# A change to a kernel

A Trainium2 kernel in Tile. Each change is traced through the code before it is run; then its result is given, and at the end why.

## The inputs

From the reference program:

~~~python
D_MODEL = 1024
BATCH = 1
SEQ = 1024
DEPTH = 1
D_PLE = 256
D_FF = 2816
NH_M = 4
DV_M = D_MODEL // 8
DK_M = DV_M // 2
CHUNK_M = 64
CONV_W = 4
NH_F = 8
DH_F = D_MODEL // 16
Q_BLOCK = 128
D_MIX = NH_M * DV_M + NH_F * DH_F
IN_SIZES = (2 * NH_M * DK_M, NH_M * DV_M, NH_M * DV_M, 2 * NH_M,
            NH_F * DH_F, NH_F * DH_F, NH_F * DH_F, NH_F)
N_IN = sum(IN_SIZES)
EPS = 1e-6
MLSTM_F_BIAS = 3.0
FOX_F_BIAS = 2.0
kernel_name = "hymba_mlstm_fox_macaron"
_drawn_inputs = setup_inputs
def setup_inputs(seed: int = 0) -> dict:
    key = jax.random.key(seed)
    ks = jax.random.split(key, 24)
    f32 = jnp.float32
    def nrm(k, shape, fan_in):
        return jax.random.normal(k, shape, f32) * fan_in ** -0.5
    def gain(k, n):
        return 1.0 + 0.02 * jax.random.normal(k, (DEPTH, n), f32)
    b_gates = jnp.concatenate(
        [0.1 * jax.random.normal(ks[9], (DEPTH, NH_M), f32),
         MLSTM_F_BIAS + 0.1 * jax.random.normal(ks[10], (DEPTH, NH_M), f32)], axis=-1)
    return {
        "x": jax.random.normal(ks[0], (BATCH, SEQ, D_MODEL), f32),
        "p": jax.random.normal(ks[1], (DEPTH, BATCH, SEQ, D_PLE), f32),
        "ffn1_norm": gain(ks[2], D_MODEL),
        "ffn1_w_gate": nrm(ks[3], (DEPTH, D_MODEL, D_FF), D_MODEL),
        "ffn1_w_up": nrm(ks[4], (DEPTH, D_MODEL, D_FF), D_MODEL),
        "ffn1_w_down": nrm(ks[5], (DEPTH, D_FF, D_MODEL), D_FF),
        "mix_norm": gain(ks[6], D_MODEL),
        "w_in": nrm(ks[7], (DEPTH, D_MODEL, N_IN), D_MODEL),
        "conv_qk": nrm(ks[8], (DEPTH, CONV_W, 2 * NH_M * DK_M), CONV_W),
        "b_mlstm_gates": b_gates,
        "b_fox_f": FOX_F_BIAS + 0.1 * jax.random.normal(ks[11], (DEPTH, NH_F), f32),
        "mlstm_out_norm": gain(ks[12], NH_M * DV_M),
        "fox_out_norm": gain(ks[13], NH_F * DH_F),
        "w_out": nrm(ks[14], (DEPTH, D_MIX, D_MODEL), D_MIX),
        "ffn2_norm": gain(ks[15], D_MODEL),
        "ffn2_w_gate": nrm(ks[16], (DEPTH, D_MODEL, D_FF), D_MODEL),
        "ffn2_w_up": nrm(ks[17], (DEPTH, D_MODEL, D_FF), D_MODEL),
        "ffn2_w_down": nrm(ks[18], (DEPTH, D_FF, D_MODEL), D_FF),
        "ple_gate_norm": gain(ks[19], D_MODEL),
        "w_ple_gate": nrm(ks[20], (DEPTH, D_MODEL, D_MODEL), D_MODEL),
        "w_ple_proj": nrm(ks[21], (DEPTH, D_PLE, D_MODEL), D_PLE),
        "ple_proj_norm": gain(ks[22], D_MODEL),
        "final_norm": 1.0 + 0.02 * jax.random.normal(ks[23], (D_MODEL,), f32),
    }
def setup_inputs(seed=0):
    import zlib
    import numpy as np
    out = dict(_drawn_inputs(seed))
    spreads = {}
    factors = {'ffn1_norm': 5.541,
     'mix_norm': 2.888,
     'mlstm_out_norm': 58.832,
     'fox_out_norm': 35.842,
     'ffn2_norm': 8.0,
     'ple_gate_norm': 64.0,
     'ple_proj_norm': 60.92,
     'final_norm': 8.47}
    for name, (base, spread) in spreads.items():
        noise = np.random.default_rng([zlib.crc32(name.encode()), seed]).standard_normal(out[name].shape)
        drawn = base * np.exp(spread * noise) if base else spread * noise
        out[name] = __import__('jax').numpy.asarray(drawn.astype(out[name].dtype))
    for name, factor in factors.items():
        out[name] = (out[name] * factor).astype(out[name].dtype)
    return out
~~~

## The kernel

This version passes the check below. Parts that the changes do not touch are left out, as marked.

~~~python
from contextlib import ExitStack
import concourse.bass as bass
import concourse.tile as tile
from concourse import mybir
from concourse._compat import with_exitstack
from concourse.masks import make_identity
F32 = mybir.dt.float32
F32R = mybir.dt.float32r
AF = mybir.ActivationFunctionType
ALU = mybir.AluOpType
AX = mybir.AxisListType
PSUM = bass.MemoryType.PSUM
P = 128
S = 1024
D = 1024
DFF = 2816
DPLE = 256
NT = S // P
FILL=[(0,0),(0,0),(0,0),(3,0),(3,0),(4,1),(2,2),(2,3)]
KT = D // P
EPS = 1e-6
class Net:
    def __init__(self, ctx, tc):
        self.tc = tc
        self.nc = nc = tc.nc
        pool = lambda name, **kw: ctx.enter_context(tc.tile_pool(reuse_waits="tile", name=name, **kw))
        self.cp = pool("cp", bufs=1)
        self.dp = pool("dp", bufs=1, space=bass.MemoryType.DRAM)
        self.rp = pool("rp", bufs=4)
        self.wp = pool("wp", bufs=4)
        self.xp = pool("xp", bufs=4)
        self.sp = pool("sp", bufs=4)
        self.ps = pool("ps", bufs=2, space=PSUM)
        self.ident = self.cp.tile([P, P], F32, tag="ident", name="ident")
        make_identity(nc, self.ident)
        self.mhalf = self.cp.tile([P, 8], F32, tag="mhalf", name="mhalf")
        nc.vector.memset(self.mhalf, -0.5)
        self.hD = self.dp.tile([P, NT, D], F32, tag="hD", name="hD")
        self.yD = self.dp.tile([P, KT, 2, S], F32, tag="yD", name="yD")
        self.tD = self.dp.tile([P, 3, 4, 512], F32, tag="tD", name="tD")
        self.xnD = self.dp.tile([P, 4, D], F32, tag="xnD", name="xnD")
        self.ppD = self.dp.tile([P, NT, D], F32, tag="ppD", name="ppD")
        self.hidD = self.dp.tile([P, DFF // P, S], F32, tag="hidD", name="hidD")
        self.crow = self.dp.tile([8, 4, S], F32, tag="crow", name="crow")
    def raw_cols(self, w, c0):
        r = self.rp.tile([P, KT, P], F32, tag="raw", name="raw")
        self.nc.sync.dma_start(out=r, in_=w[:, c0:c0 + P].rearrange("(k p) n -> p k n", p=P))
        return r
    def raw_rows(self, w, r0):
        r = self.rp.tile([P, D], F32, tag="raw", name="raw")
        self.nc.sync.dma_start(out=r, in_=w[r0:r0 + P, :])
        return r
    def split(self, raw, pool=None, tag="w"):
        pool = pool or self.wp
        shape = list(raw.shape)
        hi = pool.tile(shape, F32R, tag=tag + "hi", name=tag + "hi")
        lo = pool.tile(shape, F32R, tag=tag + "lo", name=tag + "lo")
        self.split_from(hi, lo, raw)
        return hi, lo
    def split2(self, raw):
        return [self.split(raw[:, 4 * j:4 * j + 4, :]) for j in range(2)]
    def row_bcast(self, row, name):
        t = self.rp.tile([P, row.shape[-1]], F32, tag="raw", name=name)
        self.nc.sync.dma_start(out=t, in_=row.partition_broadcast(P))
        return t
    def acc(self, name="acc"):
        return self.ps.tile([P, 512], F32, tag="acc", name=name, bufs=1)
    def tr(self, name="tr"):
        return self.ps.tile([P, 4, P], F32, tag="tr", name=name, bufs=2)
    def mm3(self, out, ahi, alo, bhi, blo, first, last):
        mm = self.nc.tensor.matmul
        mm(out, ahi, bhi, start=first, stop=False)
        mm(out, ahi, blo, start=False, stop=False)
        mm(out, alo, bhi, start=False, stop=last)
    def split_from(self, hi, lo, src):
        self.nc.scalar.copy(out=hi, in_=src)
        self.nc.vector.tensor_tensor(out=lo, in0=src, in1=hi.bitcast(F32), op=ALU.subtract)
    def rsqrt(self, v):
        r = self.sp.tile(list(v.shape), F32, tag=f"r{v.shape[-1]}", name="r")
        self.nc.gpsimd.tensor_tensor(out=r, in0=v, in1=self.mhalf[:, :v.shape[-1]], op=ALU.pow)
        return r
    def norm_rows(self, src, gain, dst):
        nc = self.nc
        ss = self.sp.tile([P, 1], F32, tag="ss", name="ss")
        nc.scalar.activation(out=dst, in_=src, func=AF.Square, accum_out=ss)
        v = self.sp.tile([P, 1], F32, tag="v", name="v")
        nc.vector.tensor_scalar(out=v, in0=ss, scalar1=1.0 / D, scalar2=EPS, op0=ALU.mult, op1=ALU.add)
        nc.vector.scalar_tensor_tensor(out=dst, in0=src, scalar=self.rsqrt(v), in1=gain, op0=ALU.mult, op1=ALU.mult)
    def xunit(self):
        return tuple(self.xp.tile([P, 4, 512], F32R, tag=t, name=t) for t in ("xhi", "xlo"))
    def new_xt(self):
        return [[self.xunit() for _ in range(2)] for _ in range(2)]
    def normer(self, src, gain, dst, pool=None, lag=2):
# ... lines 94 to 96 left out
        def transposes(i, xn):
            for b, (hi, lo) in enumerate(dst(i)):
                pt = self.tr()
                for j in range(4):
                    k = 4 * b + j
                    nc.tensor.transpose(pt[:, j, :], xn[:, k * P:(k + 1) * P], self.ident)
                self.split_from(hi, lo, pt)
        def step(i):
            if i is not None:
                xn = pool.tile([P, D], F32, tag="raw", name="xn")
                self.norm_rows(src(i), gain, xn)
                queue.append((i, xn))
            while queue and (i is None or len(queue) > lag):
                transposes(*queue.pop(0))
        def rows(i):
            xn = pool.tile([P, D], F32, tag="raw", name="xn")
            self.norm_rows(src(i), gain, xn)
            queue.append((i, xn))
        step.rows = rows
        step.next = lambda: transposes(*queue.pop(0))
        return step
    def into(self, xt):
        def dst(i):
            c = (i % 4) * P
            return [[t[:, :, c:c + P] for t in u] for u in xt[i // 4]]
        return dst
    def wino_put(self, B, name, rows, i):
        if "ps" in B:
            pt = B["ps"].tile([P, 512], F32, tag="pp", name="pt", bufs=5).rearrange("p (a b) -> p a b", a=4)
        else:
            pt = self.tr()
        for j in range(4):
            self.nc.tensor.transpose(pt[:, j, :], rows[:, j * P:(j + 1) * P], self.ident)
        c = (i % 4) * P
        hi, lo = B[name]
        self.split_from(hi[:, :, c:c + P], lo[:, :, c:c + P], pt)
    def wino_normer(self, src, gain, B, rows, bufs):
        nc = self.nc
        queue, kept = [], []
        def step(i):
            if i < 4 and bufs[2]:
                xn = rows.tile([P, D], F32, tag="xk", name="xn", bufs=bufs[2])
                kept.append(xn)
            else:
                xn = rows.tile([P, D], F32, tag="xn", name="xn", bufs=bufs[0])
# ... lines 142 to 147 left out
            elif i >= 4:
                o = self.rp.tile([P, D], F32, tag="raw", name="xo")
# ... lines 150 to 153 left out
        def finish():
            i, xn, o = queue.pop(0)
            a, b = xn[:, 0:512], xn[:, 512:1024]
            if i < 4:
                self.wino_put(B, "B11", a, i)
                self.wino_put(B, "B21", b, i)
                return
            oa, ob = o[:, 0:512], o[:, 512:1024]
            sub = lambda d, x, y, e=nc.vector: e.tensor_tensor(out=d, in0=x, in1=y, op=ALU.subtract)
            t3 = rows.tile([P, 512], F32, tag="t3", name="t3", bufs=bufs[1])
            self.wino_put(B, "B22", b, i)
            sub(t3, b, a, nc.gpsimd)
            sub(a, a, oa)
            self.wino_put(B, "T1", a, i)
            sub(oa, b, a)
            sub(ob, ob, oa, nc.gpsimd)
            for n, t in enumerate((oa, t3, ob)):
                nc.sync.dma_start(out=self.tD[:, n, i - 4, :], in_=t)
        step.last = finish
        return step
    def wino_rest(self, B, name):
        hi, lo = B[name]
        pts = []
        for i in range(4):
            pts.append(B["ps"].tile([P, 512], F32, tag="pp", name="pt", bufs=5).rearrange("p (a b) -> p a b", a=4))
            for j in range(4):
                self.nc.tensor.transpose(pts[i][:, j, :], lo[:, i, j * P:(j + 1) * P].bitcast(F32), self.ident)
        for i, pt in enumerate(pts):
            self.split_from(hi[:, :, i * P:i * P + P], lo[:, :, i * P:i * P + P], pt)
    def swiglu(self, B, w_gate, w_up, pools):
        nc = self.nc
        ops = []
        def pair(m, which, s):
            w = (w_gate, w_up)[which]
            st = {}
            def blk(t, k):
                if t not in st:
                    st[t] = self.raw_cols(w, (m + (t == "b")) * P)
                return st[t][:, 4 * k:4 * k + 4, :]
            def comb(name, x, y, op):
                st[name] = pools["tmp"].tile([P, 4, P], F32, tag="S", name=name, bufs=3)
                nc.vector.tensor_tensor(out=st[name], in0=x(), in1=y(), op=op)
                return st[name]
            a0 = "a0" if m == 0 else "a"
            A11, A12, A21, A22 = (lambda: blk("a", 0)), (lambda: blk("a", 1)), (lambda: blk("b", 0)), (lambda: blk("b", 1))
            S1 = lambda: comb("S1", A21, A22, ALU.add)
            S2 = lambda: comb("S2", lambda: st["S1"], A11, ALU.subtract)
            S3 = lambda: comb("S3", A11, A21, ALU.subtract)
            def S4():
                S2()
                return comb("S4", A12, lambda: st["S2"], ALU.subtract)
            def S2_again():
                if m:
                    return st["S2"]
                S1()
                return S2()
            t2k = lambda name, tag, bufs=2: pools["tmp"].tile([P, 512], F32, tag=tag, name=name, bufs=bufs)
            add = lambda d, x, y: nc.vector.tensor_tensor(out=d, in0=x, in1=y, op=ALU.add)
            def slot(r, c):
                if which == 1:
                    return t2k("t", "u" if c else "t")
                if c not in s:
                    s[c] = pools["tmp"].tile([P, 2, 512], F32, tag="s", name="s")
                s[r, c] = s[c][:, r, :]
                return s[r, c]
            def out(r, c, x, y, t):
                add(t, x, y)
                if which == 0:
                    nc.scalar.activation(out=t, in_=t, func=AF.Silu)
                    return
                nc.vector.tensor_tensor(out=t, in0=t, in1=s[r, c], op=ALU.mult)
                nc.sync.dma_start(out=self.hidD[:, m + r, c * 512:c * 512 + 512], in_=t)
# ... lines 226 to 245 left out
            def op(n, left, right):
                def prep():
                    st[n] = self.split(left())
                def run():
                    acc = pools["ps"].tile([P, 512], F32, tag="pp", name="pp", bufs=5)
                    (ah, al), (bh, bl) = st[n], B[right]
                    for k in range(4):
                        self.mm3(acc, ah[:, k, :], al[:, k, :], bh[:, k, :], bl[:, k, :], k == 0, k == 3)
                    after(n, acc)
                return prep, run
            return [op(1, lambda: blk(a0, 0), "B11"), op(2, lambda: blk(a0, 1), "B21"), op(5, S1, "T1"), op(3, S4, "B22"),
                    op(6, S2_again, "T2"), op(7, S3, "T3"), op(4, A22, "T4")]
        for m in range(0, DFF // P, 2):
# ... lines 259 to 261 left out
        early, ahead = 4, 2
        done = ran = 0
        def prep(n):
            nonlocal done
            while done < min(n, len(ops)):
                ops[done][0]()
                done += 1
        def products(hi=len(ops)):
            nonlocal ran
            while ran < hi:
                if ran >= early:
                    prep(ran + 1 + ahead)
                ops[ran][1]()
                ran += 1
        return lambda: prep(early), products
    def down(self, h, w_down, after=None):
        nc, tc = self.nc, self.tc
        with tc.tile_pool(reuse_waits="tile", name="dn", bufs=4, side="right") as dn, \
                tc.tile_pool(reuse_waits="tile", name="dps", bufs=1, space=PSUM) as ps:
            def load(m):
                hid = self.rp.tile([P, S], F32, tag="raw", name="hid")
# ... lines 283 to 286 left out
                else:
                    u = tuple(dn.tile([P, 4, 512], F32R, tag=t, name=t) for t in ("uhi", "ulo"))
# ... lines 289 to 295 left out
            for m in range(0, DFF // P, 2):
                cur, nxt = nxt, []
                for i in range(NT):
# ... lines 299 to 301 left out
                    for nh in range(2):
                        cs = slice(nh * 512, nh * 512 + 512)
                        acc = ps.tile([P, 512], F32, tag="dn", name="dn", bufs=5)
# ... lines 305 to 310 left out
    def ffn(self, h, gain, w_gate, w_up, w_down, norms, after, bufs, early=False):
        B = {n: self.xunit() for n in ("B11", "B21", "B22", "T1")}
        pools = {}
        prepare, products = self.swiglu(B, w_gate, w_up, pools)
        with ExitStack() as ctx:
            pool = lambda name, on=ctx, **kw: on.enter_context(self.tc.tile_pool(reuse_waits="tile", name=name, **kw))
            def working():
                pools["tmp"] = pool("ft", bufs=2)
                B["ps"] = pools["ps"] = pool("fps", bufs=1, space=PSUM)
            with ExitStack() as rows:
                step = self.wino_normer(lambda i: h[:, i, :], gain, B, pool("nr", rows, bufs=1, side="right"), bufs)
                if early:
                    working()
# ... lines 324 to 330 left out
            for n in ("T2", "T3", "T4"):
                B[n] = tuple(xb.tile([P, 4, 512], F32R, tag=n + t, name=n + t) for t in ("hi", "lo"))
# ... lines 333 to 338 left out
    def ple_rows(self, p, w_proj, ps):
        nc = self.nc
        with self.tc.tile_pool(reuse_waits="tile", name="pe", bufs=1, side="right") as pe:
            def rows(i):
                pt = self.tr()
                for k in range(2):
                    nc.tensor.transpose(pt[:, k, :], pr[i // 4][:, i % 4, k * P:(k + 1) * P], self.ident)
                ph, pl = (pe.tile([P, 2, P], F32R, tag=n, name=n, bufs=2) for n in ("ph", "pl"))
                self.split_from(ph, pl, pt[:, 0:2])
                return ph, pl
            pr = [self.rp.tile([P, NT // 2, DPLE], F32, tag="raw", name="pr") for _ in range(2)]
# ... lines 350 to 356 left out
            for i in range(NT):
# ... lines 358 to 360 left out
                o = self.rp.tile([P, D], F32, tag="raw", name="pp")
                for nh in range(2):
                    cs = slice(nh * 512, nh * 512 + 512)
                    acc = ps.tile([P, 512], F32, tag="pp", name="pp", bufs=5)
# ... lines 365 to 369 left out
                    yield
def weave(main, fill, frac):
    a = b = 0.0
    live = True
    for cost in main:
        if cost is None:
            b += next(fill, 0.0)
            continue
        a += cost
        while live and b < frac * a:
            cost = next(fill, -1)
            if cost is None:
                break
            live = cost != -1
            b += cost
    for cost in fill:
        assert cost is not None
def proj_stream(N, w, xt, jobs, bank=None):
    def get(j):
        c = jobs[j][0]
        return N.split2(N.raw_cols(w, c) if isinstance(c, int) else c())
    nxt = get(0)
    for j, (_, sink, ready) in enumerate(jobs):
        cur = nxt
        while ready is not None and not ready():
            yield None
        for half in range(2):
            acc = bank() if bank else N.acc("pj")
            for k in range(KT):
                (hi, lo), (xh, xl), j4 = cur[k // 4], xt[half][k // 4], k % 4
                N.mm3(acc, hi[:, j4, :], lo[:, j4, :], xh[:, j4, :], xl[:, j4, :], k == 0, k == KT - 1)
                yield 0.65
            if half == 0 and j + 1 < len(jobs):
                nxt = get(j + 1)
            sink(half, acc)
def run_all(gen):
    for _ in gen:
        pass
C_MQK, C_MV, C_MO, C_MIF, C_FQ, C_FK, C_FV, C_FF = 0, 512, 1024, 1536, 1544, 2056, 2568, 3080
NCH = 8
BIG = -(2.0 ** 100)
class Mix:
    def __init__(self, N, a):
        self.N, self.tc, self.nc = N, N.tc, N.nc
        self.a = a
        self.w = a["w_in"][0]
    def consts(self, pool):
        nc, N = self.nc, self.N
        self.ident_r = pool.tile([P, P], F32R, tag="ident_r", name="ident_r")
        nc.vector.tensor_copy(out=self.ident_r, in_=N.ident)
        m = N.rp.tile([P, P], F32, tag="raw", name="mask")
        nc.vector.memset(m, 0.0)
        nc.gpsimd.affine_select(out=m, in_=m, pattern=[[-1, P]], compare_op=ALU.is_ge, fill=BIG, base=0,
                                channel_multiplier=1)
        self.mask_r = pool.tile([P, P], F32R, tag="mask_r", name="mask_r")
        nc.vector.tensor_copy(out=self.mask_r, in_=m)
        rows = N.rp.tile([24, P], F32, tag="raw", name="prow")
# ... lines 427 to 431 left out
        self.cols = pool.tile([P, 24], F32, tag="pcol", name="pcol")
        nc.vector.tensor_copy(out=self.cols, in_=pt[:, 0, :24])
    def gate_weights(self):
        nc, N = self.nc, self.N
        raw = N.rp.tile([P, KT, P], F32, tag="raw", name="raw_g")
        nc.vector.memset(raw, 0.0)
        wv = self.w.rearrange("(k p) n -> p k n", p=P)
        nc.sync.dma_start(out=raw[:, :, 0:4], in_=wv[:, :, C_MIF:C_MIF + 4])
        nc.sync.dma_start(out=raw[:, :, 32:36], in_=wv[:, :, C_MIF + 4:C_MIF + 8])
        nc.sync.dma_start(out=raw[:, :, 64:72], in_=wv[:, :, C_FF:C_FF + 8])
        return raw
    def gates(self, xt, keep, gp, bank):
        nc, N = self.nc, self.N
        if True:
            t = lambda name, dt=F32, shape=(P, S): gp.tile(list(shape), dt, tag=name, name=name)
# ... lines 447 to 452 left out
            G = t("G")
            def sink(half, acc):
                nc.scalar.activation(out=G[:, half * 512:half * 512 + 512], in_=acc, func=AF.Identity, bias=bias)
            run_all(proj_stream(N, self.w, xt, [(self.gate_weights, sink, None)], bank))
            yield 0.0
            A = t("A")
# ... lines 459 to 467 left out
            B = t("A")
# ... lines 469 to 471 left out
            z = slice(0, 4)
            ch3 = lambda x: x.rearrange("p (c l) -> p c l", l=P)[z]
            lf0, b0, m = t("T1"), t("T2"), t("T3")
            nc.scalar.copy(out=lf0[z], in_=lf[32:36])
# ... lines 476 to 486 left out
            self.R = keep.tile([36, S], F32R, tag="R", name="R")
            self.RW = keep.tile([36, S], F32R, tag="RW", name="RW")
# ... lines 489 to 498 left out
            X = t("X")
# ... lines 500 to 506 left out
            self.tok = keep.tile([P, NCH, 3, 4], F32, tag="tok", name="tok")
# ... lines 508 to 535 left out
            for row in (0, 32):
                nc.gpsimd.affine_select(out=s32[row:row + 4, 0:4, :], in_=s32[row:row + 4, 0:4, :], pattern=[[-1, 4], [0, P]],
                                        compare_op=ALU.not_equal, fill=1.0, base=0, channel_multiplier=1)
                nc.gpsimd.affine_select(out=s32[row:row + 4, 4:6, :].rearrange("p a (b c) -> p a b c", b=2),
                                        in_=s32[row:row + 4, 4:6, :].rearrange("p a (b c) -> p a b c", b=2),
                                        pattern=[[-2, 2], [-1, 2], [0, 64]],
                                        compare_op=ALU.not_equal, fill=1.0, base=0, channel_multiplier=1)
            self.sel = keep.tile([36, 6, P], F32R, tag="sel", name="sel")
            nc.vector.tensor_copy(out=self.sel, in_=s32)
    def mlstm(self, xt, keep):
        nc, N = self.nc, self.N
        with ExitStack() as ctx:
            pool = lambda name, **kw: ctx.enter_context(self.tc.tile_pool(reuse_waits="tile", name=name, **kw))
            mk, mps = pool("mk", bufs=1), pool("mps", bufs=1, space=PSUM)
            mt = None
            qk = mk.tile([P, 4, S], F32, tag="qk", name="qk")
            v1 = mk.tile([P, NCH, 4, 129], F32, tag="v1", name="v1")
            G1 = mk.tile([P, 4, S], F32, tag="G1", name="G1")
            qw = mk.tile([P, 2, S], F32, tag="qw", name="qw")
            dec = mk.tile([P, 2, NCH], F32, tag="dec", name="dec")
            nc.gpsimd.memset(v1[:, :, :, 128:129], 1.0)
            zin = {}
            def qk_sink(ct):
                def sink(half, acc):
                    if half == 0:
                        zin[ct] = mk.tile([P, S + 3], F32, tag="zin", name="zin", bufs=2)
# ... lines 562 to 564 left out
                    if half == 1:
                        o = qk[:, ct, :]
                        tap = lambda j: self.cols[:, 4 * j + ct:4 * j + ct + 1]
                        nc.vector.tensor_scalar(out=o, in0=zt[:, 0:S], scalar1=tap(0), scalar2=None, op0=ALU.mult)
                        for j in range(1, 4):
# ... lines 570 to 574 left out
            def v_sink(hd):
                def sink(half, acc):
                    vt = mt.tile([P, 512], F32, tag="vt", name="vt")
                    nc.scalar.copy(out=vt, in_=acc)
                    pt = N.tr()
                    for j in range(4):
                        nc.tensor.transpose(pt[:, j, :], vt[:, j * P:(j + 1) * P], N.ident)
                    nc.vector.tensor_copy(out=v1[:, 4 * half:4 * half + 4, hd, 0:128], in_=pt)
                return sink
            def o_sink(hd):
                def sink(half, acc):
                    nc.scalar.copy(out=G1[:, hd, half * 512:half * 512 + 512], in_=acc)
                    if half == 1 and hd % 2 == 1:
                        nc.scalar.activation(out=G1[:, hd - 1:hd + 1, :], in_=G1[:, hd - 1:hd + 1, :], func=AF.Sigmoid)
                        opened.append(hd // 2)
                return sink
            bank = lambda: mps.tile([P, 512], F32, tag="num", name="pj", bufs=2)
            with self.tc.tile_pool(reuse_waits="tile", name="gp", bufs=1) as gp:
                g = self.gates(xt, keep, gp, bank)
                next(g)
                weave(g, proj_stream(N, self.w, xt, [(C_MQK + ct * P, qk_sink(ct), None) for ct in range(4)], bank), 1.7)
            mt = pool("mt", bufs=2)
            run_all(proj_stream(N, self.w, xt, [(C_MV + hd * P, v_sink(hd), None) for hd in range(4)], bank))
            def main():
                for pr in range(2):
                    wb = mk.tile([P, S], F32, tag="zin", name="wb", bufs=2)
                    for half in range(2):
                        d = mps.tile([P, 512], F32, tag="D", name="wd")
# ... lines 603 to 609 left out
                C = [mk.tile([P, 258], F32, tag=f"C{pr}", name=f"C{pr}") for pr in range(2)]
# ... lines 611 to 613 left out
                for c in range(NCH):
                    ts = slice(c * P, c * P + P)
                    d = mps.tile([P, 4, P], F32, tag="D", name="d")
# ... lines 617 to 619 left out
                    E = mt.tile([P, 4, P], F32, tag="E", name="E")
# ... lines 621 to 624 left out
                    PT = mt.tile([P, 2, 2, P], F32, tag="PT", name="PT")
                    for a in range(2):
                        o = 64 * a
                        st = mps.tile([P, 2, P], F32, tag="ST", name="st", bufs=2)
# ... lines 629 to 633 left out
                    if c < NCH - 1:
# ... lines 635 to 637 left out
                        kw = mt.tile([P, 4, 64], F32, tag="kw", name="kw", bufs=1)
# ... lines 639 to 641 left out
                    for pr in range(2):
                        num = mps.tile([P, 512], F32, tag="num", name="num", bufs=2)[:, 0:258].rearrange("p (a c) -> p a c", a=2)
# ... lines 644 to 647 left out
                        if c < NCH - 1:
                            dl = mps.tile([P, 258], F32, tag="D", name="dl")
# ... lines 650 to 660 left out
                        dn = N.sp.tile([P, 2], F32, tag="dn2", name="dn2")
# ... lines 662 to 665 left out
                        sq = mt.tile([P, 2, P], F32, tag="sq", name="sq", bufs=1)
                        nc.scalar.activation(out=sq, in_=num[:, :, 0:128], func=AF.Square)
                        ss = N.sp.tile([P, 2], F32, tag="ss2", name="ss2")
# ... lines 669 to 671 left out
                        if c % 4 == 0:
                            ysb[c // 4, pr] = (mk, mt)[c // 4].tile([P, 2, 4, P], F32, tag=("zin", "ysb")[c // 4], name="ysb", bufs=2)
# ... lines 674 to 676 left out
                        todo += [(c // 4, pr) for pr in range(2)]
                    for item in [x for x in todo if x[1] in opened]:
                        todo.remove(item)
                        yield from back(ysb[item], *item)
                while todo:
                    if todo[0][1] in opened:
                        yield from back(ysb[todo[0]], *todo.pop(0))
                    else:
                        yield None
            def back(y, half, pr):
                for a in range(2):
                    hd = 2 * pr + a
                    pt = N.tr()
                    for j in range(4):
                        nc.tensor.transpose(pt[:, j, :], y[:, a, j, :], N.ident)
                    yg = mt.tile([P, 512], F32, tag="vt", name="yg")
                    nc.vector.scalar_tensor_tensor(out=yg, in0=pt.rearrange("p a b -> p (a b)"),
                                                   scalar=self.cols[:, 16 + hd:17 + hd],
                                                   in1=G1[:, hd, half * 512:half * 512 + 512], op0=ALU.mult, op1=ALU.mult)
                    self.put_y(mt, hd, half, yg)
                    yield 0.5
            opened = []
            fill = proj_stream(N, self.w, xt, [(C_MO + hd * P, o_sink(hd), None) for hd in range(4)])
            weave(main(), fill, 1.05)
    def put_y(self, pool, k, half, src, gain=None, bufs=2, tags=("yhi", "ylo")):
        nc, N = self.nc, self.N
        hi, lo = (pool.tile([P, 512], F32R, tag=t, name=t, bufs=bufs) for t in tags)
        if gain is None:
            N.split_from(hi, lo, src)
        else:
            nc.scalar.activation(out=hi, in_=src, func=AF.Copy, scale=gain)
            nc.vector.scalar_tensor_tensor(out=lo, in0=src, scalar=gain, in1=hi.bitcast(F32), op0=ALU.mult, op1=ALU.subtract)
        cs = slice(half * 512, half * 512 + 512)
        nc.sync.dma_start(out=N.yD[:, k, 0, cs], in_=hi.bitcast(F32))
        nc.sync.dma_start(out=N.yD[:, k, 1, cs], in_=lo.bitcast(F32))
    def fox(self, xt):
        nc, N = self.nc, self.N
        mm = nc.tensor.matmul
        with self.tc.tile_pool(reuse_waits="tile", name="xk", bufs=1) as xk, self.tc.tile_pool(reuse_waits="tile", name="xt", bufs=2) as xq, \
                self.tc.tile_pool(reuse_waits="tile", name="xps", bufs=1, space=PSUM) as xps:
            NSET = 3
            sets = []
            for s in range(NSET):
                q1, k1, q2, k2 = (xk.tile([P, S], F32R, tag=f"{n}{s}", name=f"{n}{s}") for n in ("q1", "k1", "q2", "k2"))
                nc.gpsimd.memset(q2[64:68].bitcast(F32), 1.0)
                nc.gpsimd.memset(k2[64:68].bitcast(F32), 1.0)
                sets.append((q1, k1, q2, k2))
            V = {}
            def q_sink(p):
                def sink(half, acc):
                    cs = slice(half * 512, half * 512 + 512)
                    for a in range(2):
                        hd = 2 * p + a
                        q1, _, q2, _ = sets[hd % NSET]
                        if half == 0:
                            nc.sync.dma_start(out=q2[66:68, :].bitcast(F32), in_=N.crow[hd, 0:2, :])
                        src, lo = slice(64 * a, 64 * a + 64), slice(64 - 64 * a, 128 - 64 * a)
                        nc.scalar.mul(out=q1[src, cs], in_=acc[src], mul=0.125)
                        nc.vector.scalar_tensor_tensor(out=q1[lo, cs], in0=acc[src], scalar=0.125,
                                                       in1=q1[src, cs].bitcast(F32), op0=ALU.mult, op1=ALU.subtract)
                        if half == 1:
                            nc.sync.dma_start(out=q2[0:64, :].bitcast(F32), in_=q1[src, :].bitcast(F32))
                return sink
            def k_sink(p):
                def sink(half, acc):
                    cs = slice(half * 512, half * 512 + 512)
                    for a in range(2):
                        hd = 2 * p + a
                        _, k1, _, k2 = sets[hd % NSET]
                        if half == 0:
                            nc.sync.dma_start(out=k2[64:66, :].bitcast(F32), in_=N.crow[hd, 2:4, :])
                        src, lo = slice(64 * a, 64 * a + 64), slice(64 - 64 * a, 128 - 64 * a)
                        nc.scalar.copy(out=k1[src, cs], in_=acc[src])
                        if half == 1:
                            nc.sync.dma_start(out=k1[lo, :].bitcast(F32), in_=k1[src, :].bitcast(F32))
                        nc.vector.tensor_tensor(out=k2[0:64, cs], in0=acc[src], in1=k1[src, cs].bitcast(F32), op=ALU.subtract)
                    if half == 1:
                        done["proj"] = p + 1
                return sink
            def v_sink(p):
                def sink(half, acc):
                    if half == 0:
                        V[p] = xq.tile([P, NT, 4, 64], F32R, tag="V", name="V")
                    vt = xq.tile([P, 512], F32, tag="t2k", name="fvt")
                    nc.scalar.copy(out=vt, in_=acc)
                    later(1, lambda: back(vt, half))
                def back(vt, half):
                    pt = N.tr()
                    for j in range(4):
                        nc.tensor.transpose(pt[:, j, :], vt[:, j * P:(j + 1) * P], N.ident)
                    vv = V[p][:, 4 * half:4 * half + 4]
                    pv = pt.rearrange("p j (a c) -> p j a c", a=2)
                    nc.scalar.copy(out=vv[:, :, 0:4:3, :], in_=pv)
                    nc.vector.tensor_tensor(out=vv[:, :, 1:3, :], in0=pv, in1=vv[:, :, 0:4:3, :].bitcast(F32), op=ALU.subtract)
                return sink
            def jobs(p):
                free = lambda: 2 * p - 2 < done["head"]
                return [(C_FV + p * P, v_sink(p), None), (C_FQ + p * P, q_sink(p), free), (C_FK + p * P, k_sink(p), free)]
            O, L, done = {}, {}, {"head": 0, "proj": 0}
            def scores(hd, qb):
                p, a = divmod(hd, 2)
                q1, k1, q2, k2 = sets[hd % NSET]
                pm = []
                for i in (2 * qb, 2 * qb + 1):
                    n = (i + 1) * P
                    ts = slice(i * P, i * P + P)
                    sc = xps.tile([P, S], F32, tag="S", name="sc", bufs=2)
                    for s0 in range(0, n, 512):
                        ss = slice(s0, min(n, s0 + 512))
                        mm(sc[:, ss], q1[:, ts], k1[:, ss], start=True, stop=False)
                        if ss.stop == n:
                            mm(sc[:, n - P:n], self.ident_r, self.mask_r, start=False, stop=False)
                        mm(sc[:, ss], q2[0:68, ts], k2[0:68, ss], start=False, stop=True)
                    mx = N.sp.tile([P, 1], F32, tag="mx", name="mx")
                    nc.vector.tensor_reduce(out=mx, in_=sc[:, :n], axis=AX.X, op=ALU.max, negate=True)
                    pr = xq.tile([P, (6 + 2 * (qb % 2)) * P], F32, tag=f"P{qb % 2}", name="pr")
                    nc.scalar.activation(out=pr[:, :n], in_=sc[:, :n], func=AF.Exp, bias=mx, accum_out=L[p][:, i, a:a + 1])
                    pm.append(pr)
                    yield 0.1 + 2 * n * 0.00043
                return pm
            def values(hd, qb, pm):
                p, a = divmod(hd, 2)
                ot = xps.tile([P, 256], F32, tag="ot", name="ot")
                def products(jj, th, tl):
                    last = jj == qb
                    for j2 in range(2):
                        v = V[p][:, 2 * jj + j2, 2 * a:2 * a + 2, :].rearrange("p a c -> p (a c)")
                        lo = 1 if last and j2 else 0
                        for part in (th, tl):
                            mm(ot[:, lo * P:], v, part[:, 2 * j2 + lo:2 * j2 + 2, :].rearrange("p a c -> p (a c)"),
                               start=jj == 0 and j2 == 0 and part is th,
                               stop=last and j2 == 1 and part is tl)
                    if last:
                        cs = slice(qb * 256, qb * 256 + 256)
                        hi, lo = slice(64 * a, 64 * a + 64), slice(64 - 64 * a, 128 - 64 * a)
                        tmp = xq.tile([P, 256], F32, tag="tmp", name="tmp", bufs=1)
                        nc.scalar.copy(out=tmp[hi], in_=ot[lo])
                        nc.vector.tensor_tensor(out=O[p][hi, cs], in0=ot[hi], in1=tmp[hi], op=ALU.add)
                        if a == 1 and qb % 2 == 1:
                            later(1, lambda: finish(p, qb // 2))
                for jj in range(qb + 1):
                    pt = N.tr()
                    for j2 in range(2):
                        for i2 in range(2):
                            j = 2 * jj + j2
                            if j <= 2 * qb + i2:
                                nc.tensor.transpose(pt[:, 2 * j2 + i2, :], pm[i2][:, j * P:(j + 1) * P], N.ident)
                    th = xq.tile([P, 4, P], F32R, tag="th", name="th", bufs=4)
                    tl = xq.tile([P, 4, P], F32R, tag="tl", name="tl", bufs=4)
                    if jj == qb:
                        N.split_from(th[:, 0:2], tl[:, 0:2], pt[:, 0:2])
                        N.split_from(th[:, 3:4], tl[:, 3:4], pt[:, 3:4])
                    else:
                        N.split_from(th, tl, pt)
                    later(3, lambda jj=jj, th=th, tl=tl: products(jj, th, tl))
                    yield 0.45 + tick()
            steps, queue = [0], []
            def later(n, fn):
                queue.append((steps[0] + n, fn))
            def tick(n=1):
                cost = 0.0
                for _ in range(n):
                    steps[0] += 1
                    due = [fn for at, fn in queue if at <= steps[0]]
                    queue[:] = [x for x in queue if x[0] > steps[0]]
                    for fn in due:
                        fn()
                        cost += 0.45
                return cost
            def finish(p, half):
                pt = N.tr()
                for j in range(4):
                    c = (4 * half + j) * P
                    nc.tensor.transpose(pt[:, j, :], O[p][:, c:c + P], N.ident)
                sq = xq.tile([P, 4, P], F32, tag="t2k", name="sq")
                nc.scalar.activation(out=sq, in_=pt, func=AF.Square)
                ss = N.sp.tile([P, 8], F32, tag="ss8", name="ss8")
                nc.vector.tensor_reduce(out=ss, in_=sq.rearrange("p j (a c) -> p (j a) c", a=2), axis=AX.X, op=ALU.add)
                l = L[p][:, 4 * half:4 * half + 4, :].rearrange("p i a -> p (i a)")
                v = N.sp.tile([P, 8], F32, tag="v8", name="v8")
                nc.vector.scalar_tensor_tensor(out=v, in0=l, scalar=EPS, in1=l, op0=ALU.mult, op1=ALU.mult)
                nc.vector.scalar_tensor_tensor(out=v, in0=ss, scalar=1.0 / 64, in1=v, op0=ALU.mult, op1=ALU.add)
                r = N.rsqrt(v)
                yn = xq.tile([P, 4, P], F32, tag="t2k", name="yn")
                nc.vector.tensor_tensor(out=yn.rearrange("p j (a c) -> p (j a) c", a=2),
                                        in0=pt.rearrange("p j (a c) -> p (j a) c", a=2),
                                        in1=r.unsqueeze(2).to_broadcast([P, 8, 64]), op=ALU.mult)
                def back():
                    pt = N.tr()
                    for j in range(4):
                        nc.tensor.transpose(pt[:, j, :], yn[:, j, :], N.ident)
                    self.put_y(xq, 4 + p, half, pt.rearrange("p a b -> p (a b)"), self.cols[:, 20 + p:21 + p], 4, ("th", "tl"))
                later(3, back)
            def attention():
                prev = None
                for hd in range(8):
                    p, a = divmod(hd, 2)
                    if a == 0:
                        O[p] = xq.tile([P, S], F32, tag="O", name="O")
                        L[p] = xq.tile([P, NT, 2], F32, tag="L", name="L")
                        while done["proj"] <= p:
                            yield None
                    for qb in range(4):
                        pm = yield from scores(hd, qb)
                        if qb == 3:
                            done["head"] = hd + 1
                        if prev is not None:
                            yield from values(*prev)
                        prev = (hd, qb, pm)
                yield from values(*prev)
                while queue:
                    yield tick()
            bank = lambda: xps.tile([P, S], F32, tag="S", name="pj", bufs=2)[:, 0:512]
            run_all(proj_stream(N, self.w, xt, jobs(0), bank))
            def fill():
                yield from proj_stream(N, self.w, xt, [j for p in range(1, 4) for j in jobs(p)])
                yield from self.out_m()
            weave(attention(), fill(), 1.2)
    def out_m(self):
        nc, N = self.nc, self.N
        y = [N.xunit() for _ in range(2)]
        w = [N.xunit() for _ in range(2)]
        for half in range(2):
            cs = slice(half * 512, half * 512 + 512)
            for part in range(2):
                nc.sync.dma_start(out=y[half][part].bitcast(F32), in_=N.yD[:, 0:4, part, cs])
        for k in range(4):
            raw = N.raw_rows(self.a["w_out"][0], k * P)
            for nh in range(2):
                N.split_from(w[nh][0][:, k, :], w[nh][1][:, k, :], raw[:, nh * 512:nh * 512 + 512])
        for i in range(NT):
            hr = N.rp.tile([P, D], F32, tag="raw", name="hr")
            nc.sync.dma_start(out=hr, in_=N.hD[:, i, :])
            yh, yl = y[i // 4]
            ts = slice((i % 4) * P, (i % 4) * P + P)
            for nh in range(2):
                cs = slice(nh * 512, nh * 512 + 512)
                acc = N.acc("om")
                for k in range(4):
                    N.mm3(acc, yh[:, k, ts], yl[:, k, ts], w[nh][0][:, k, :], w[nh][1][:, k, :], k == 0, k == 3)
                    yield 0.65
                nc.vector.tensor_tensor(out=hr[:, cs], in0=acc, in1=hr[:, cs], op=ALU.add)
            nc.sync.dma_start(out=N.hD[:, i, :], in_=hr)
    def out_f(self, h, after):
        nc, N = self.nc, self.N
        with self.tc.tile_pool(reuse_waits="tile", name="wo", bufs=1) as wo, self.tc.tile_pool(reuse_waits="tile", name="wops", bufs=1, space=PSUM) as ps:
            y = [wo.tile([P, 4, S], F32R, tag=t, name=t) for t in ("yfh", "yfl")]
            w = [wo.tile([P, 4, S], F32R, tag=t, name=t) for t in ("wfh", "wfl")]
            for k in range(4):
                raw = N.raw_rows(self.a["w_out"][0], 512 + k * P)
                N.split_from(w[0][:, k, :], w[1][:, k, :], raw)
                for part in range(2):
                    nc.sync.dma_start(out=y[part][:, k, :].bitcast(F32), in_=N.yD[:, 4 + k, part, :])
            for i in range(NT):
                nc.sync.dma_start(out=h[:, i, :], in_=N.hD[:, i, :])
                ts = slice(i * P, i * P + P)
                for nh in range(2):
                    cs = slice(nh * 512, nh * 512 + 512)
                    acc = ps.tile([P, 512], F32, tag="o", name="acc", bufs=4)
                    for k in range(4):
                        N.mm3(acc, y[0][:, k, ts], y[1][:, k, ts], w[0][:, k, cs], w[1][:, k, cs], k == 0, k == 3)
                    nc.vector.tensor_tensor(out=h[:, i, cs], in0=acc, in1=h[:, i, cs], op=ALU.add)
                after(i)
def embed(N, h, p, g, w, w_proj, proj_norm, final_norm, out, xg):
    nc, tc = N.nc, N.tc
    with tc.tile_pool(reuse_waits="tile", name="pg", bufs=1) as pg, tc.tile_pool(reuse_waits="tile", name="pps", bufs=1, space=PSUM) as ps:
        g_proj = pg.tile([P, D], F32, tag="gp", name="gp")
        nc.sync.dma_start(out=g_proj, in_=proj_norm.partition_broadcast(P))
        g_fin = pg.tile([P, D], F32, tag="gf", name="gf")
        nc.sync.dma_start(out=g_fin, in_=final_norm.partition_broadcast(P))
        for i in range(NT):
            t = N.rp.tile([P, D], F32, tag="raw", name="t")
            nc.sync.dma_start(out=t, in_=N.ppD[:, i, :])
            ss = N.sp.tile([P, 1], F32, tag="ss", name="ss")
            o = pg.tile([P, D], F32, tag="o", name="o", bufs=2)
            nc.scalar.activation(out=o, in_=t, func=AF.Square, accum_out=ss)
            v = N.sp.tile([P, 1], F32, tag="v", name="v")
            nc.vector.tensor_scalar(out=v, in0=ss, scalar1=1.0 / D, scalar2=EPS, op0=ALU.mult, op1=ALU.add)
            r = N.rsqrt(v)
            nc.vector.scalar_tensor_tensor(out=t, in0=t, scalar=r, in1=g_proj, op0=ALU.mult, op1=ALU.mult)
            xi = xg(i)
            s2 = N.sp.tile([P, 2], F32, tag="dn2", name="s2")
            for nh in range(2):
                if nh == 1:
                    xg(i, True)
                cs = slice(nh * 512, nh * 512 + 512)
                acc = ps.tile([P, 512], F32, tag="g", name="g", bufs=3)
                for k in range(KT):
                    (hi, lo), (wh, wl), j4 = xi[k // 4], w[k // 4][nh], k % 4
                    N.mm3(acc, hi[:, j4, :], lo[:, j4, :], wh[:, j4, :], wl[:, j4, :], k == 0, k == KT - 1)
                s = N.rp.tile([P, 512], F32, tag="raw", name="s")
                nc.scalar.activation(out=s, in_=acc, func=AF.Sigmoid)
                nc.vector.tensor_tensor(out=s, in0=s, in1=t[:, cs], op=ALU.mult)
                nc.vector.tensor_tensor(out=h[:, i, cs], in0=s, in1=h[:, i, cs], op=ALU.add)
                nc.scalar.activation(out=o[:, cs], in_=h[:, i, cs], func=AF.Square, accum_out=s2[:, nh:nh + 1])
            v = N.sp.tile([P, 1], F32, tag="v", name="v")
            nc.vector.tensor_tensor(out=v, in0=s2[:, 0:1], in1=s2[:, 1:2], op=ALU.add)
            nc.vector.tensor_scalar(out=v, in0=v, scalar1=1.0 / D, scalar2=EPS, op0=ALU.mult, op1=ALU.add)
            r = N.rsqrt(v)
            for nh in range(2):
                cs = slice(nh * 512, nh * 512 + 512)
                nc.vector.scalar_tensor_tensor(out=o[:, cs], in0=h[:, i, cs], scalar=r, in1=g_fin[:, cs],
                                               op0=ALU.mult, op1=ALU.mult)
                nc.sync.dma_start(out=out[i * P:(i + 1) * P, cs], in_=o[:, cs])
@with_exitstack
def layer(ctx, tc, x, p, ffn1_norm, ffn1_w_gate, ffn1_w_up, ffn1_w_down, mix_norm, w_in, conv_qk,
          b_mlstm_gates, b_fox_f, mlstm_out_norm, fox_out_norm, w_out, ffn2_norm, ffn2_w_gate, ffn2_w_up,
          ffn2_w_down, ple_gate_norm, w_ple_gate, w_ple_proj, ple_proj_norm, final_norm, out, stop=None):
    nc = tc.nc
    N = Net(ctx, tc)
    M = Mix(N, dict(w_in=w_in, conv_qk=conv_qk, b_mlstm_gates=b_mlstm_gates, b_fox_f=b_fox_f,
                    mlstm_out_norm=mlstm_out_norm, fox_out_norm=fox_out_norm, w_out=w_out))
    xv = x[0].rearrange("(i p) d -> p i d", p=P)
    ov = out[0].rearrange("(i p) d -> p i d", p=P)
    with tc.tile_pool(reuse_waits="tile", name="h1", bufs=1) as hp:
        h = hp.tile([P, NT, D], F32, tag="h", name="h")
        rows = lambda i: h[:, i, :]
        nc.sync.dma_start(out=h[:, 0, :], in_=xv[:, 0, :])
        g1 = N.row_bcast(ffn1_norm[0], "g1")
        def norms(step, prepare, products, pools):
            fill = N.ple_rows(p[0, 0], w_ple_proj[0], pools["ps"])
            next(fill)
            for i in range(1, NT):
                nc.sync.dma_start(out=h[:, i, :], in_=xv[:, i, :])
            todo = FILL
            for i in range(NT):
                step(i)
                for _ in range(todo[i][0]):
                    next(fill, None)
                if i == 1:
                    prepare()
                products(todo[i][1])
            for _ in fill:
                pass
        state = {}
        def after(i):
            if i == 0:
                state["xt"] = N.new_xt()
                state["step"] = N.normer(rows, N.row_bcast(mix_norm[0], "gm"), N.into(state["xt"]), lag=1)
            nc.sync.dma_start(out=N.hD[:, i, :], in_=h[:, i, :])
            state["step"](i)
        N.ffn(h, g1, ffn1_w_gate[0], ffn1_w_up[0], ffn1_w_down[0], norms, after, (3, 1, 4), True)
        xt = state["xt"]
# ... lines 1020 to 1024 left out
    with tc.tile_pool(reuse_waits="tile", name="keep", bufs=1) as keep:
# ... lines 1026 to 1030 left out
    if True:
        hp = ctx.enter_context(tc.tile_pool(reuse_waits="tile", name="h2", bufs=1))
        h = hp.tile([P, NT, D], F32, tag="h", name="h")
        rows = lambda i: h[:, i, :]
        xs, wg, state = {}, [], {}
        def new_xg(i):
            xs[i] = [tuple(N.wp.tile([P, 4, P], F32R, tag=t, name="g" + t) for t in ("whi", "wlo")) for _ in range(2)]
            return xs[i]
        def after(i):
            if i == 0:
                for k4 in range(2):
                    wg.append([N.xunit() for _ in range(2)])
                    for k in range(4):
                        raw = N.raw_rows(w_ple_gate[0], (4 * k4 + k) * P)
                        for nh in range(2):
                            wh, wl = wg[k4][nh]
                            N.split_from(wh[:, k, :], wl[:, k, :], raw[:, nh * 512:nh * 512 + 512])
                state["step"] = N.normer(rows, N.row_bcast(ple_gate_norm[0], "gpl"), new_xg, lag=1)
            if i < 2:
                state["step"].rows(i)
        def norms(step, prepare, *_):
            def each(i):
                if i == 2:
                    prepare()
                step(i)
            M.out_f(h, each)
# ... lines 1057 to 1060 left out
        def next_xg(i, between=False):
            step = state["step"]
            if between:
                if i + 1 < NT:
                    step.next()
                return
            if i == 0:
                step.next()
            if i + 2 < NT:
                step.rows(i + 2)
            return xs[i]
        embed(N, h, p[0, 0], None, wg, w_ple_proj[0], ple_proj_norm[0], final_norm, out[0], next_xg)
_INS = ["x", "p", "ffn1_norm", "ffn1_w_gate", "ffn1_w_up", "ffn1_w_down", "mix_norm", "w_in", "conv_qk",
        "b_mlstm_gates", "b_fox_f", "mlstm_out_norm", "fox_out_norm", "w_out", "ffn2_norm", "ffn2_w_gate",
        "ffn2_w_up", "ffn2_w_down", "ple_gate_norm", "w_ple_gate", "w_ple_proj", "ple_proj_norm", "final_norm"]
def kernel(**inputs):
# ... lines 1077 to 1081 left out
    for name in _INS:
        a = np.ascontiguousarray(inputs[name])
        arrays[f"in_{name}_dram"] = a
        args.append(nc.dram_tensor(f"in_{name}_dram", a.shape, mybir.dt.from_np(a.dtype), kind="ExternalInput").ap())
    out = nc.dram_tensor("out_0_dram", (1, S, D), F32, kind="ExternalOutput").ap()
# ... lines 1087 to 1091 left out
~~~

## The check

Each version is built for the chip and then run in the instruction-level simulator with its race detector on. The run must end, and the outputs must be finite and agree with the reference within bounds. A version can fail by a data race, a semaphore race, a deadlock, NaN or inf, wrong values, a read of memory that it has not written, or a refusal by the build. The simulator fills memory that was never written with NaN and refuses most reads of bytes that still belong to an earlier tile. Tile gives a tile its slot at its first write; tiles of one tag take their slots in the order in which the code first writes them, while other ready work may be reordered; a deadlock over slots is found when the kernel is built.

## Change 1, to the kernel above

~~~diff
--- before.py
+++ after.py
@@ -891,7 +891,7 @@
             def fill():
                 yield from proj_stream(N, self.w, xt, [j for p in range(1, 4) for j in jobs(p)])
                 yield from self.out_m()
-            weave(attention(), fill(), 1.2)
+            weave(attention(), fill(), 1.3)
     def out_m(self):
         nc, N = self.nc, self.N
         y = [N.xunit() for _ in range(2)]
~~~

### Trace

1. The diff has one hunk. `weave(attention(), fill(), 1.2)` becomes `1.3`. No shape or operand changes. The emission order in `fox` changes between attention and the fill (projections p=1..3, then `out_m`). This touches tags `V` (bufs=2), `tr` (2 PSUM slots), `t2k`, `acc`, and the q/k sets.

2. Set reuse. Pair p writes heads 2p and 2p+1 into `sets[hd % NSET]`. p=1 takes sets 2 and 0 after head 0; p=2 takes sets 1 and 2 after `done["head"]`≥3; p=3 takes sets 0 and 1 after ≥5. `free = lambda: 2 * p - 2 < done["head"]` holds at any fraction, so this closes.

3. The V jobs have `ready` None. `V[p] = xq.tile(..., tag="V")` has two slots, so V[3] needs the slot of V[1], whose last reader is `products` of the last step of values(3,3). Can V[3]'s backs be emitted before that, and what do they hold? `back` takes `pt = N.tr()`, and only the copy and subtract into V free that pt.

4. Fill costs: each job is 16×0.65=10.4. Job order is V1, Q1, K1, V2, Q2, K2, V3. The V3 sinks run once the budget passes 62.4+5.2=67.6 (half 0) and 72.8 (half 1). The Q2 gate stops the fill for a while, but `yield None` adds no cost, so the loop `while live and b < frac * a` catches up afterwards.

5. Main costs: scores(hd,qb) costs 0.2+0.11008(4qb+3), or 4.763 per head. Values steps number 10 per head, one tick each: head 3 has ticks 31..40, and values(3,3) has 37..40. `later(3, ...)` is called before its tick, so the product of step t fires at t+2. Each step costs 0.9, except the first two at 0.45. `finish` and its back add 0.45 each, at ticks 16, 19, 23, 26, 36, 39. Each V back adds 0.45; the two of V0 remain queued from `run_all` and fire at tick 1.

6. With 1.3, after scores(3,3) and before tick 34: ticks 1..33 give 28.8, four finish events 1.8, six V backs 2.7, four heads of scores 19.05. That is a=52.35 and 1.3a=68.06>67.6. The half-0 sink has run, and its back fires at tick 34.

7. After tick 36: 31.5+2.25+3.15+19.05=55.95, so 1.3a=72.74, just under 72.8. The first yield of scores(4,0) adds 0.21, giving 73.0, and the half-1 sink runs. Its back fires at tick 37. If the true sum fell short by more than the second yield of scores(4,0) makes up, tick 37 adds at least 0.9 and the back fires at tick 38.

8. State after both backs: `tr` has `bufs=2`. The half-0 pt waits for its first V[3] write, hence for V[1] to be released. The half-1 pt waits for writes into the same V[3]. V[2] has the other V slot and is needed by heads 4 and 5. Both `tr` slots are thus held.

9. Does releasing V[1] need another `tr` tile? Steps 39 and 40 (jj=2,3 of values(3,3)) each take `pt = N.tr()`, transpose, split into th/tl, then run `products`, which reads `V[1]`. Tiles of one tag are first written in code order, so these pts come after both V3 pts. They need a slot that only the V[3] copies free, and those copies need V[1] released by these very products. Reordering other ready work cannot break this cycle.

10. Cross-check at 1.2. Half 0 needs a>56.33, reached after tick 37 (56.9), so its back fires at tick 38. Half 1 needs a>60.67. After tick 40 a=60.53, so its sink runs in scores(4,1) and its back fires at tick 41. By then the pts of steps 39 and 40 precede it in code order. Only one `tr` slot was held, which agrees with the old version passing.

11. V[2] under 1.3: half 0 needs a>28.0. Ticks 1..18 give 15.3, plus 0.45, 1.8 and scores through (2,0) 10.06, so a=27.6; after tick 19 it is 28.95, and the back fires at tick 20. The step-20 pt is emitted before its tick. Half 1 (a>32) comes later still, so V[2] closes without a cycle.

12. Ranking: the one fault is the slot cycle among `tr`, V[3] and V[1], fixed by emission order and independent of timing. Race tracking and values are not reached, since the build should find the deadlock first. The forecast is a deadlock.

Verdict before the run: it deadlocks (chance of passing: 5 in 100).

### Result

The version deadlocked.

~~~text
DeadlockException: Deadlock detected!
Tile xhi_9675 (needed by I-9683, InstDMACopy from kernel.py::902) is waiting for a slot of tag 'xhi' (without tag= or offset=, a tile's tag is its name) of pool 'xp' (bufs=4); all of that tag's slots are held by xhi_5570, xhi_5572, xhi_5574, xhi_5576.
Tile xlo_9676 (needed by I-9684, InstDMACopy from kernel.py::902) is waiting for a slot of tag 'xlo' (without tag= or offset=, a tile's tag is its name) of pool 'xp' (bufs=4); all of that tag's slots are held by xlo_5571, xlo_5573, xlo_5575, xlo_5577.
Tile V_9159 (needed by I-9185, InstTensorCopy from kernel.py::769) is waiting for a slot of tag 'V' (without tag= or offset=, a tile's tag is its name) of pool 'xt' (bufs=2); all of that tag's slots are held by V_7944, V_8568.
Tile hr_9711 (needed by I-9712, InstDMACopy from kernel.py::909) is waiting for a slot of tag 'raw' of pool 'rp' (bufs=4); all of that tag's slots are held by raw_9687, raw_9693, raw_9699, raw_9705.
Tile pr_9355 (needed by I-9356, InstActivation from kernel.py::793) is waiting for a slot of tag 'P1' of pool 'xt' (bufs=2); all of that tag's slots are held by pr_9131, pr_9144.
Tile sc_9380 (needed by I-9381, InstMatmult from kernel.py::786) is waiting for a slot of tag 'S' of pool 'xps' (bufs=2); all of that tag's slots are held by sc_9349, sc_9357.
Tile tr_9295 (needed by I-9296, InstMatmult from kernel.py::823) is waiting for a slot of tag 'tr' (without tag= or offset=, a tile's tag is its name) of pool 'ps' (bufs=2); all of that tag's slots are held by tr_9180, tr_9288.
Tile pj_9556 (needed by I-9557, InstMatmult from kernel.py::72) is waiting for a slot of tag 'acc' of pool 'ps' (bufs=1); all of that tag's slots are held by pj_9525.
If the tiles on a line above must be live at the same time, raise bufs= for their tag or give some of them another tag.
  line 1087, in kernel: with tile.TileContext(nc) as tc:
~~~

## Trying a fix

Step 9 found this cycle. V_9159 is V[3], kept out by V_7944, which is V[1]; tr_9180 and tr_9288 are its two backs, and tr_9295 from line 823 is the values transpose that they keep out. A repair must hold V[3] back until that step's tile is emitted.

~~~diff
--- before.py
+++ after.py
@@ -772,6 +772,7 @@
             def jobs(p):
                 free = lambda: 2 * p - 2 < done["head"]
-                return [(C_FV + p * P, v_sink(p), None), (C_FQ + p * P, q_sink(p), free), (C_FK + p * P, k_sink(p), free)]
-            O, L, done = {}, {}, {"head": 0, "proj": 0}
+                vfree = lambda: 2 * p - 2 <= done["values"]
+                return [(C_FV + p * P, v_sink(p), vfree), (C_FQ + p * P, q_sink(p), free), (C_FK + p * P, k_sink(p), free)]
+            O, L, done = {}, {}, {"head": 0, "proj": 0, "values": 0}
             def scores(hd, qb):
                 p, a = divmod(hd, 2)
@@ -883,4 +884,5 @@
                         if prev is not None:
                             yield from values(*prev)
+                            done["values"] = prev[0] + (prev[1] == 3)
                         prev = (hd, qb, pm)
                 yield from values(*prev)
~~~

The V[3] sinks now follow step 40, so every transpose tile that V[1]'s readers need precedes both backs. The remaining products take no tr slot. Pairs 0 and 1 are never gated, and the gates of 2 and 3 open before heads 4 and 6. The new risk is a burst of both V[3] sinks before tick 41; t2k has two slots and the previous yn has its back at 39. No tile is added. Chance of passing: 88 in 100.

The patched version passed the check.

The pass confirms the cycle through V[3] and `tr`; the patched version was not run on a chip. It removes the cycle and keeps 1.3, but orders more than the cycle needs: all of V[3]'s projection now follows values(3,3), where the failing version emitted it among the attention steps before that call's second step. V[2] is gated by the same line, though step 11 found it safe. In the cause, "until that step's tile" is too early if it means tr_9295, and holding all of V[3] back is more than is needed: it is enough that the second V[3] back comes after step 40's tile, as at 1.2.

## Why change 1 failed

The rule is in the stated check: tiles of one tag are first written in code order. A tile that waits for another tag's slot keeps its own, so both `tr` slots may not wait for `V[3]` while readers of `V[1]` still need `tr` tiles. At 1.2 only the emission order protected these lines: just one of the two V[3] backs came before the last tile of values(3,3).

On a chip. The build stops while the instructions are being ordered, so no program exists and nothing reaches a chip.

The trace in hindsight. The forecast was right. Step 9 decided it, resting on steps 6 to 8. The ids narrow step 7's open tick: between the two V[3] backs the printed code emits steps 35 to 37 with the products of steps 33 to 35, finish(1,0) (pair 1, half 0) and scores(4,0), plus 21 fill matmuls and the second `fvt` tile and copy. With the `ot` tile of values(3,3) and head 4's `O` and `L` tiles this fills the 101 ids from 9187 to 9287, so half 1's back fired at tick 37. The waiting `values` tile is then step 38's, and step 9's 39 and 40 are two of three blocked steps. The sums 52.35, 55.95, 56.9 and 60.53 recount.

To carry over. When a weave fraction changes, recount at which step each filled tile's evacuation is emitted. Check that tiles waiting for a slot cannot take every slot of a tag still needed by the readers that free it.
